# A change to a kernel

A Trainium2 kernel in Tile for eight cores. Each change is traced through the code before it is run; then its result is given, and at the end why.

## The inputs

From the reference program:

~~~python
D_MODEL = 2048
BATCH = 1
SEQ = 256
DEPTH = 1
GRID_W = 64
CTX_LEN = 256
EPS = 1e-6
MLA_HEADS = 8
MLA_NOPE = 128
MLA_ROPE = 64
MLA_V = 128
MLA_Q_RANK = 512
MLA_KV_RANK = 512
MLA_SCALE = (MLA_NOPE + MLA_ROPE) ** -0.5
ROPE_BASE = 10000.0
NA_HEADS = 4
NA_HEAD_DIM = 128
NA_KH = 8
NA_KW = 16
NA_SCALE = NA_HEAD_DIM ** -0.5
FN_GROUPS = 4
FN_CH = 128
MLA_WIDTH = MLA_HEADS * MLA_V
NA_WIDTH = NA_HEADS * NA_HEAD_DIM
FN_WIDTH = FN_GROUPS * FN_CH
MIX_WIDTH = MLA_WIDTH + NA_WIDTH + FN_WIDTH
IN_SPLITS = (MLA_Q_RANK, MLA_KV_RANK, MLA_ROPE, NA_WIDTH, NA_WIDTH, NA_WIDTH, FN_WIDTH)
IN_COLS = sum(IN_SPLITS)
D_FF = 5632
CONV_W = 3
Q_BLOCK = 128
kernel_name = 'hybrid_mla_natten_fnet_convffn_prefix'
_drawn_inputs = setup_float32
def setup_float32(seed: int = 0) -> dict:
    key = jax.random.key(0)
    ks = jax.random.split(key, 24)
    D = D_MODEL
    def nrm(k, shape, scale):
        return jax.random.normal(k, shape, jnp.float32) * scale
    return {
        'x': nrm(ks[0], (BATCH, SEQ, D), 1.0),
        'c': nrm(ks[1], (BATCH, D), 1.0),
        'ctx': nrm(ks[2], (BATCH, CTX_LEN, D), 1.0),
        'c_ctx': nrm(ks[3], (D,), 1.0),
        'w_mod': nrm(ks[4], (DEPTH, D, 6 * D), D ** -0.5),
        'b_mod': nrm(ks[5], (DEPTH, 6 * D), 0.02),
        'g_attn': 1.0 + nrm(ks[6], (DEPTH, D), 0.02),
        'g_ffn': 1.0 + nrm(ks[7], (DEPTH, D), 0.02),
        'w_in': nrm(ks[8], (DEPTH, D, IN_COLS), D ** -0.5),
        'g_q': 1.0 + nrm(ks[9], (DEPTH, MLA_Q_RANK), 0.02),
        'w_uq': nrm(ks[10], (DEPTH, MLA_Q_RANK, MLA_HEADS * (MLA_NOPE + MLA_ROPE)), MLA_Q_RANK ** -0.5),
        'g_kv': 1.0 + nrm(ks[11], (DEPTH, MLA_KV_RANK), 0.02),
        'w_ukv': nrm(ks[12], (DEPTH, MLA_KV_RANK, MLA_HEADS * (MLA_NOPE + MLA_V)), MLA_KV_RANK ** -0.5),
        'na_rpb': nrm(ks[13], (DEPTH, NA_HEADS, 2 * NA_KH - 1, 2 * NA_KW - 1), 0.1),
        'w_fnet': nrm(ks[14], (DEPTH, FN_GROUPS, FN_CH, FN_CH), FN_CH ** -0.5),
        'w_out': nrm(ks[15], (DEPTH, MIX_WIDTH, D), MIX_WIDTH ** -0.5),
        'w_up': nrm(ks[16], (DEPTH, D, 2 * D_FF), D ** -0.5),
        'conv_w': nrm(ks[17], (DEPTH, CONV_W, 2 * D_FF), CONV_W ** -0.5),
        'conv_b': nrm(ks[18], (DEPTH, 2 * D_FF), 0.02),
        'w_down': nrm(ks[19], (DEPTH, D_FF, D), D_FF ** -0.5),
        'g_final': 1.0 + nrm(ks[20], (D,), 0.02),
    }
def setup_float32(seed=0):
    import zlib
    import numpy as np
    out = dict(_drawn_inputs(seed))
    spreads = {}
    factors = {'g_attn': 8.0,
     'g_ffn': 3.832,
     'g_q': 8.0,
     'g_kv': 8.0,
     'na_rpb': 8.0,
     'conv_b': 4.87,
     'g_final': 2.891}
    for name, (base, spread) in spreads.items():
        noise = np.random.default_rng([zlib.crc32(name.encode()), seed]).standard_normal(out[name].shape)
        drawn = base * np.exp(spread * noise) if base else spread * noise
        out[name] = __import__('jax').numpy.asarray(drawn.astype(out[name].dtype))
    for name, factor in factors.items():
        out[name] = (out[name] * factor).astype(out[name].dtype)
    return out
def setup_inputs():
    return {k: jnp.asarray(v).astype(jnp.bfloat16) for k, v in setup_float32(0).items()}
~~~

## The kernel

This version passes the check below. Parts that the changes do not touch are left out, as marked.

~~~python
import math
import numpy as np
import ml_dtypes
import concourse.bass as bass
from concourse import mybir
from concourse.kernels.custom_comms.operand import DstId, remote_transfer
from concourse.libnrt import PhysicalAddress, get_dma_mask_from_physical, logical_to_physical_core_id
BF = mybir.dt.bfloat16
F32 = mybir.dt.float32
HF = mybir.dt.float16
U16 = mybir.dt.uint16
ACT = mybir.ActivationFunctionType
OP = mybir.AluOpType
AX = mybir.AxisListType
EPS = 1e-6
MLA_SCALE = (128 + 64) ** -0.5
NA_SCALE = 128 ** -0.5
CORES = ("core_a", "core_b", "hbm")
GROUPS = [list(range(8))]
NEG = -1e30
def input_shard_spec():
    return {
        "x": (None, None, CORES),
        "ctx": (None, None, CORES),
        "w_out": (None, None, CORES),
        "w_down": (None, None, CORES),
        "w_ukv": (None, None, CORES),
    }
def _constants():
# ... lines 30 to 36 left out
    big = np.concatenate([np.cos(ang), np.sin(ang), mask[::-1]], 1)
# ... lines 38 to 40 left out
    C = (np.cos(a2) * s).reshape(2, 128, 2, 128)
    S = (-np.sin(a2) * s).reshape(2, 128, 2, 128)
# ... lines 43 to 53 left out
def kernel(tc, ins, outs):
    nc = tc.nc
    out = outs[0]
    c_big, c_dft, c_rope = _constants()
    t_big = nc.inline_tensor(c_big, name="c_big")
    t_dft = nc.inline_tensor(c_dft, name="c_dft")
    t_rope = nc.inline_tensor(c_rope, name="c_rope")
    V, A, T, G, SP = nc.vector, nc.scalar, nc.tensor, nc.gpsimd, nc.sync
    sync_dep = mybir.DependencyInfo(mybir.DependencyClass.Sync, mybir.DependencyReason.DATA)
    with tc.sbuf_pool(name="ov", bufs=1) as ov, tc.sbuf_pool(name="wt", bufs=1) as wp, tc.sbuf_pool(name="sb", bufs=1) as sb, \
            tc.psum_pool(name="ps", bufs=8) as pp, \
            tc.manual_schedule(engines={mybir.EngineType.PE, mybir.EngineType.DVE, mybir.EngineType.Activation, mybir.EngineType.SP, mybir.EngineType.Pool}):
        def psum(dt=F32):
            return pp.tile([128, 512 if dt == F32 else 1024], dt, tag="bank", name="bank")
        def st(shape, dt, name):
            return sb.tile(shape, dt, name=name)
        stream = []
        def wdma(out_ap, in_ap, after=None, ahead=1150000):
            d = SP.dma_start(out=out_ap, in_=in_ap)
            if after is not None:
                tc.add_manual_dep(d.ins, after.ins.name, sync_dep, reason="exchange first")
            run = in_ap.shape[-1] * 2
            size = 2 * math.prod(in_ap.shape) * (1 if run >= 512 else 2)
            total = 0
            for prev, n in reversed(stream):
                total += n
                if total >= ahead:
                    tc.add_manual_dep(d.ins, prev.ins.name, sync_dep, reason="stream depth")
                    break
            stream.append((d, size))
            return d
        dummy = st([128, 1], F32, "dummy")
        V.memset(dummy[:], 0.0)
        def preload(func, in_ap):
            A.activation(out=dummy[0:in_ap.shape[0], :], in_=in_ap, func=func, scale=0.0)
        pid = SP.partition_id()
        head = pid // 2
        half = pid % 2
        preload(ACT.Silu, dummy[:])
        xc = ov.tile([128, 4, 256], BF, name="xc", offset=72 * 1024)
        A.dma_start(out=xc[:, 0:2, :], in_=ins["x"][0].rearrange("(t p) c -> p t c", p=128))
        A.dma_start(out=xc[:, 2:4, :], in_=ins["ctx"][0].rearrange("(t p) c -> p t c", p=128))
        cc_raw = st([128, 2, 16], BF, "cc_raw")
        A.dma_start(out=cc_raw[:, 0, :], in_=ins["c"][0].rearrange("(p k) -> p k", p=128))
        A.dma_start(out=cc_raw[:, 1, :], in_=ins["c_ctx"].rearrange("(p k) -> p k", p=128))
        big = st([128, 320], BF, "big")
        eye = st([128, 512], BF, "eye")
        V.memset(eye[:], 0.0)
        for i, (base, ch) in enumerate(((0, 1), (-127, 1))):
            e = eye[:, i * 128:i * 128 + 128]
            G.affine_select(out=e, in_=e, compare_op=OP.not_equal, fill=1.0, base=base, pattern=[[-1 if i == 0 else 1, 128]], channel_multiplier=ch)
        og = ov.tile([128, 8, 256], HF, name="og", offset=0)
        nfg = ov.tile([128, 2, 8, 128], HF, name="nfg", offset=4 * 1024)
        cg = ov.tile([128, 8, 2, 256], HF, name="cg", offset=8 * 1024)
        cst = st([128, 8, 2], F32, "cst")
        sst = st([128, 8, 4], F32, "sst")
        hT = ov.tile([128, 2, 8, 256], HF, name="hT", offset=16 * 1024 + 256)
        krq = st([128, 8, 4, 8], HF, "krq")
        krg = st([128, 8, 4, 8], HF, "krg")
        xg = st([128, 8, 516], BF, "xg")
        xsg = st([128, 8, 6], U16, "xsg")
        kvbA = ov.tile([128, 2, 512], HF, name="kvbA", offset=48 * 1024 + 256)
        kvbB = ov.tile([128, 384], HF, name="kvbB", offset=50 * 1024 + 256)
        def open_block(bufs, n):
            cm = tc.collective(replica_groups=GROUPS, shared_outs=bufs, sems=n)
            return cm, cm.__enter__()
        def bcast(cc, i, dst, src, repeat):
            cc.remote_dma_broadcast_einops(dst, src, remote_sem=cc.sems[i], repeat=repeat)
            cc.wait_inc(cc.sems[i], 16, acquire=[dst])
        def sends(cc, *steps):
            for arm in tc.SwitchCoreId([mybir.EngineType.Pool]):
                r = arm.logical % 8
                for i, plan, far, near in steps:
                    free, transfers, todo = 0xFFFF, [], []
                    for d, dst, src in plan(r):
                        to = logical_to_physical_core_id(arm.logical - r + d, arm.node_id_4, trn_type="TRN2")
                        mask = get_dma_mask_from_physical(int(arm) % 128, to)
                        todo.append((bin(mask).count("1"), mask, PhysicalAddress.from_phys(to, node_id=arm.node_id_4), dst, src))
                    for n, mask, pa, dst, src in sorted(todo, key=lambda e: e[0]):
                        mine = 0
                        for e in [e for e in range(16) if mask & free & 1 << e][:near if n == 16 else far]:
                            mine |= 1 << e
                        free &= ~mine
                        assert bin(mine).count("1") == (near if n == 16 else far)
                        transfers.append(remote_transfer(dst_ids=[DstId(rid=pa.rid, pnc=pa.pnc)], dma_engine_mask=mine,
                                                         remote_sem=cc.sems[i].sem, src=src, dst=dst))
                    if transfers:
                        cc.remote_dma_fused(transfers)
        blk1, cc1 = open_block([og[:], nfg[:], cg[:], cst[:], sst[:], hT[:], krq[:], krg[:], xg[:], xsg[:], kvbA[:], kvbB[:]], 14)
        prm = st([112, 128], BF, "prm")
        G.dma_start(out=prm[0:96, :], in_=ins["b_mod"][0].rearrange("(k p) -> k p", p=128))
        G.dma_start(out=prm[96:112, :], in_=ins["g_attn"][0].rearrange("(k p) -> k p", p=128))
        prm3 = st([24, 128], BF, "prm3")
        G.dma_start(out=prm3[0:4, :], in_=ins["g_q"][0].rearrange("(k p) -> k p", p=128))
        G.dma_start(out=prm3[4:8, :], in_=ins["g_kv"][0].rearrange("(k p) -> k p", p=128))
        G.dma_start(out=prm3[8:24, :], in_=ins["g_ffn"][0].rearrange("(k p) -> k p", p=128))
        ident, flip = eye[:, 0:128], eye[:, 128:256]
        cosc, sinc, maskc = big[:, 0:128], big[:, 128:256], big[:, 256:320]
        vpid = V.partition_id()
        vhalf = vpid % 2
        thalf = T.partition_id() % 2
        wm = ins["w_mod"][0].rearrange("(p k) (ch c) -> p k ch c", p=128, ch=6)
        wmod = {}
        for ch in (0, 1):
            wmod[ch] = ov.tile([128, 16, 256], BF, name=f"wmod{ch}", offset=(56 + 8 * ch) * 1024)
        for ch in (2, 4, 3, 5):
            wmod[ch] = wp.tile([128, 16, 256], BF, name=f"wmod{ch}", tag="wmodl", bufs=3)
        def ld_mod(ch, after=None, part=(0, 1), n=2, ahead=1150000):
            for kh in part:
                ks = slice(kh * 16 // n, (kh + 1) * 16 // n)
                wdma(wmod[ch][:, ks], wm[:, ks, ch, bass.ds(pid * 256, 256)], after=after, ahead=ahead)
        ld_mod(1)
        ld_mod(0)
        wi = ins["w_in"][0].rearrange("(k p) c -> p k c", p=128)
        def w_in_tile(name, off, col, n=256):
            w = ov.tile([128, 16, n], BF, name=name, offset=off)
            def half_load(kh, after=None):
                wdma(w[:, kh * 8:kh * 8 + 8, :], wi[:, kh * 8:kh * 8 + 8, col], after=after)
            return w, half_load
        w_low, ld_low = w_in_tile("w_low", 24 * 1024 + 256, bass.ds(head * 256, 256))
        w_a, ld_a = w_in_tile("w_a", 32 * 1024 + 256, bass.ds(pid // 4 * 256 + head % 2 * 512 + 1600, 256))
        w_b, ld_b = w_in_tile("w_b", 40 * 1024 + 256, bass.ds(pid // 4 * 256 + head % 2 * 1536 + 1088, 256))
        w_kro = st([128, 2, 64], BF, "w_kro")
        rope = st([128, 2, 2, 64], HF, "rope")
        ld_low(0)
        wdma(w_kro[:], ins["w_in"][0][bass.ds(pid * 256, 256), 1024:1088].rearrange("(t p) c -> p t c", p=128))
        wdma(rope[:].rearrange("p a b c -> p (a b c)"), t_rope[:, :])
        ld_low(1)
        sqd = ov.tile([128, 4, 256], BF, name="sqd", offset=78 * 1024)
        ssp = st([128, 4], F32, "ssp")
        for tt in (0, 1):
            V.scalar_tensor_tensor(out=sqd[:, tt], in0=xc[:, tt], scalar=1.0, in1=xc[:, tt], op0=OP.mult, op1=OP.mult,
                                   accum_out=ssp[:, tt:tt + 1])
        for tt in (2, 3):
# ... lines 188 to 204 left out
        V.memset(epsb[:], EPS)
        def rsqrt_mean(dst, ss, n, shape, name):
            sq_ = st(shape, F32, name + "_sq")
            A.activation(out=sq_[:], in_=ss, func=ACT.Sqrt, bias=epsb[0:shape[0], :], scale=1.0 / n)
            V.reciprocal(out=dst, in_=sq_[:])
        bcast(cc1, 0, sst[:], ssp[:], "R p f -> S p R f")
        w_uq = wp.tile([128, 4, 256], BF, name="w_uq")
        w_ukv = wp.tile([128, 4, 256], BF, name="w_ukv")
        def mod_cols(p, chs):
            for ch in chs:
                for t in range(2):
                    i = (ch * 2 + t) * 2
                    for k in range(16):
                        T.matmul(p[:, i:i + 2], lhsT=wmod[ch][:, k, t * 128:t * 128 + 128], rhs=cs[:, k, :],
                                 start=k == 0, stop=k == 15)
# ... lines 220 to 223 left out
        def mod0(kh):
            for t in range(2):
                for k in range(kh * 8, kh * 8 + 8):
                    T.matmul(pm0[t][:, 0:2], lhsT=wmod[0][:, k, t * 128:t * 128 + 128], rhs=cs[:, k, :], start=k == 0, stop=k == 15)
        ss0 = st([128, 4], F32, "ss0")
        V.tensor_reduce(out=ss0[:], in_=sst[:].rearrange("p s t -> p t s"), axis=AX.X, op=OP.add)
        rs0 = st([128, 4], F32, "rs0")
        rsqrt_mean(rs0[:], ss0[:], 2048, [128, 4], "rs0")
# ... lines 232 to 237 left out
        xn = ov.tile([128, 4, 256], HF, name="xn", offset=74 * 1024)
        for tt in range(4):
            V.tensor_scalar(out=xn[:, tt], in0=xc[:, tt], scalar1=rs0[:, tt:tt + 1], scalar2=None, op0=OP.mult)
        for v in range(2):
            for t in range(2):
# ... lines 243 to 245 left out
        V.tensor_copy(prmT[:], pt[:, 0:112])
        V.tensor_copy(bown[:], prmT[:, 0:96].rearrange("p (ch k) -> p ch k", ch=6)[:, :, bass.ds(vpid * 2, 2)])
        V.tensor_copy(gao[:], prmT[:, bass.ds(vpid * 2 + 96, 2)])
        m1 = st([128, 2, 2, 2], F32, "m1")
        A1 = st([128, 2, 2], F32, "A1")
        V.tensor_tensor(out=m1[:, 1], in0=pm1[:, 4:8].rearrange("p (t v) -> p t v", t=2),
                        in1=bown[:, 1, :].unsqueeze(2).to_broadcast([128, 2, 2]), op=OP.add)
        V.scalar_tensor_tensor(out=A1[:], in0=m1[:, 1], scalar=1.0, in1=gao[:].unsqueeze(2).to_broadcast([128, 2, 2]),
                               op0=OP.add, op1=OP.mult)
        mod0(1)
        pxr = psum(BF)
# ... lines 257 to 260 left out
        for t in range(2):
            V.tensor_scalar(out=m1[:, 0, t], in0=pm0[t][:, 0:2], scalar1=bown[:, 0, t:t + 1], scalar2=None, op0=OP.add)
        hown = ov.tile([128, 2, 8, 256], HF, name="hown", offset=76 * 1024)
        for t in range(2):
            V.tensor_scalar(out=hown[:, t, 0], in0=pxt[0][:, t * 256:t * 256 + 256], scalar1=A1[:, t, 0:1],
                            scalar2=m1[:, 0, t, 0:1], op0=OP.mult, op1=OP.add)
            A.activation(out=hown[:, t, 1], in_=pxt[1][:, t * 256:t * 256 + 256], func=ACT.Identity,
                         scale=A1[:, t, 1:2], bias=m1[:, 0, t, 1:2])
            for v in range(2):
                hi = V.tensor_copy(hown[:, t, 2 + v:8:2], hown[:, t, v].unsqueeze(1).to_broadcast([128, 3, 256]))
            cc1.remote_dma_broadcast_einops(hT[:, t], hown[:, t], remote_sem=cc1.sems[1 + t], rearrange="R p S f -> S p R f")
            cc1.wait_inc(cc1.sems[1 + t], 16, acquire=[hT[:, t]])
        A.copy(out=xsT[:].rearrange("p t c -> p (t c)"), in_=pxr[:, 0:512])
        def h_all(k):
            return hT[:, k % 2, k // 2, :]
        KS = list(range(0, 16, 2)) + list(range(1, 16, 2))
        wdma(w_ukv[:], ins["w_ukv"][0].rearrange("(k p) c -> p k c", p=128), after=hi)
        wdma(w_uq[:], ins["w_uq"][0].rearrange("(k p) c -> p k c", p=128)[:, :, bass.ds(head * 384 + half * 128, 256)])
        w_fn = st([128, 128], BF, "w_fn")
        dft = st([128, 2, 2, 128], BF, "dft")
        nabr = st([128, 157], BF, "nabr")
        rpb = ins["na_rpb"].rearrange("d h a b -> (d h a b)")
        for q in range(2):
            o = rpb[bass.ds(head * 465 - half * 62 + (6 + q) * 31 - 48, 64)]
            SP.dma_start(out=nabr[q * 64:q * 64 + 64], in_=bass.AP(tensor=o.tensor, offset=o.offset, ap=[[1, 64], [1, 157]]))
        wdma(big[:], t_big[:, :])
        ld_a(0)
        wdma(w_fn[:], ins["w_fnet"][0].rearrange("g c d -> (g c) d")[bass.ds(head * 128, 128), :])
        T.transpose(pt[:, 128:152], prm3[:], ident[0:24, 0:24])
        prmT3 = st([128, 24], F32, "prmT3")
        V.tensor_copy(prmT3[:], pt[:, 128:152])
        gown = st([128, 2], F32, "gown")
        V.tensor_copy(gown[:], prmT3[:, bass.ds(vpid // 2 * 2, 2)])
        gfo = st([128, 2], F32, "gfo")
        V.tensor_copy(gfo[:], prmT3[:, bass.ds(vpid * 2 + 8, 2)])
        pw = psum()
        def warm(n):
            for _ in range(n):
                T.matmul(pw[:], lhsT=ident, rhs=eye[:], start=True, stop=True)
        warm(5)
        def rope_nat(dst, pv, tab, t1, t2):
            V.tensor_tensor(out=t1, in0=pv, in1=tab[0], op=OP.mult)
            sv, rv, tv = [z.rearrange("p t (a b c) -> p t a b c", a=2, b=2) for z in (pv, tab[1], t2)]
            for b in range(2):
                V.tensor_tensor(out=tv[:, :, :, b, :], in0=sv[:, :, :, 1 - b, :], in1=rv[:, :, :, b, :], op=OP.mult)
            if dst is not None:
                V.tensor_tensor(out=dst, in0=t1, in1=t2, op=OP.add)
        pkr = psum()
        for tt in range(4):
            for t in range(2):
                T.matmul(pkr[:, tt * 64:tt * 64 + 64], lhsT=hown[:, t, tt // 2, tt % 2 * 128:tt % 2 * 128 + 128], rhs=w_kro[:, t, :],
                         start=t == 0, stop=t == 1)
        krp = st([128, 8, 4, 8], HF, "krp")
        kt1 = st([128, 2, 2, 64], F32, "kt1")
        pkv = pkr[:, 0:256].rearrange("p (t c) -> p t c", t=4)
        rope_nat(None, pkv[:, 0:2], (rope[:, 0], rope[:, 1]), kt1[:, 0], kt1[:, 1])
        krpv = krp[:].rearrange("p s t d -> p t s d")
        V.tensor_tensor(out=krpv[:, 0:2], in0=kt1[:, 0].rearrange("p t (s d) -> p t s d", s=8),
                        in1=kt1[:, 1].rearrange("p t (s d) -> p t s d", s=8), op=OP.add)
        V.tensor_copy(krpv[:, 2:4], pkv[:, 2:4].rearrange("p t (s d) -> p t s d", s=8))
        cc1.remote_dma_broadcast_einops(krq[:].rearrange("p s t d -> p s (t d)"), krp[:].rearrange("p s t d -> p s (t d)"),
                                        remote_sem=cc1.sems[13], rearrange="R p S f -> S p R f")
        cc1.wait_inc(cc1.sems[13], 16, acquire=[krq[:]])
        warm(2)
        pl = [psum(), psum()]
        for k in KS:
            for m in range(2):
                T.matmul(pl[m][:, 0:256], lhsT=w_low[:, k, m * 128:m * 128 + 128], rhs=h_all(k), start=k == KS[0], stop=k == KS[-1])
        low = st([128, 2, 256], HF, "low")
        lst = st([128, 2], F32, "lst")
        V.tensor_scalar(out=low[:, 0], in0=pl[0][:, 0:256], scalar1=gown[:, 0:1], scalar2=None, op0=OP.mult)
        A.mul(out=low[:, 1], in_=pl[1][:, 0:256], mul=gown[:, 1:2])
        lowsq = st([128, 2, 256], HF, "lowsq")
# ... lines 334 to 336 left out
        with nc.allow_low_precision("sum of eight"):
            V.tensor_reduce(out=krs[:], in_=krq[:].rearrange("p r t d -> p (t d) r"), axis=AX.X, op=OP.add)
        bcast(cc1, 4, krg[:].rearrange("p r t d -> p r (t d)"), krs[:], "R p f -> S p R f")
        bcast(cc1, 3, cg[:], low[:], "R p m f -> S p R m f")
        warm(4)
        pst = psum()
        for tt in range(2):
            for m in range(2):
                T.matmul(pst[:, tt:tt + 1], lhsT=lowsq[:, m, tt * 128:tt * 128 + 128], rhs=onesh[:, 0:1], start=m == 0, stop=m == 1)
        lowi = V.tensor_copy(lst[:], pst[:, 0:2])
        bcast(cc1, 9, cst[:], lst[:], "R p f -> S p R f")
        gpid = G.partition_id()
        prm2 = st([88, 64], BF, "prm2")
        for r0, src in ((0, ins["conv_w"][0]), (66, ins["conv_b"])):
            n = src.shape[0]
            for g in range(2):
                for v in range(n):
                    G.dma_start(out=prm2[r0 + v * 22 + g * 11:r0 + v * 22 + g * 11 + 11, :],
                                 in_=src[v, bass.ds(gpid * 704 + g * 5632, 704)].rearrange("(k p) -> k p", p=64))
        gfr = st([1, 256], BF, "gfr")
        G.dma_start(out=gfr[:], in_=ins["g_final"].rearrange("(a c) -> a c", a=1)[:, bass.ds(gpid * 256, 256)])
        nab = st([128, 4, 64], BF, "nab")
        rows = nabr[:]
        rows = bass.AP(tensor=rows.tensor, offset=rows.offset, ap=[rows.ap[0], [31, 4], [1, 64]])
        V.scalar_tensor_tensor(out=nab[:], in0=rows, scalar=1.0 / NA_SCALE, in1=maskc.unsqueeze(1).to_broadcast([128, 4, 64]),
                               op0=OP.mult, op1=OP.add)
        ld_a(1, after=lowi)
        ld_b(0)
        ld_b(1)
        w_out = ov.tile([128, 16, 256], BF, name="w_out", offset=101 * 1024)
        wo = ins["w_out"][0].rearrange("(k p) c -> p k c", p=128)
        for kh in range(2):
            wdma(w_out[:, kh * 8:kh * 8 + 8], wo[:, kh * 8:kh * 8 + 8])
        wu = ins["w_up"][0].rearrange("(k p) c -> p k c", p=128)
        w_up = ov.tile([128, 16, 1408], BF, name="w_up", offset=56 * 1024)
        def ld_up(gv, c0, cn, n, after=None, part=None, ahead=1150000):
            for kh in part or range(n):
                ks = slice(kh, 16, n)
                wdma(w_up[:, ks, gv * 704 + c0:gv * 704 + c0 + cn],
                     wu[:, ks, bass.ds(pid * 704 + gv * 5632 + c0, cn)], after=after, ahead=ahead)
        pa = psum()
        def a_mm(lo, hi_):
            for k in range(lo, hi_):
                for m in range(2):
                    T.matmul(pa[:, m * 256:m * 256 + 256], lhsT=w_a[:, k, m * 128:m * 128 + 128], rhs=h_all(k), start=k + m == 0, stop=k + m == 16)
        warm(3)
        a_mm(0, 8)
        krn = st([128, 4, 64], HF, "krn")
        V.tensor_copy(krn[:].rearrange("p t (s d) -> p t s d", s=8), krg[:].rearrange("p s t d -> p t s d"))
        pk2 = psum(HF)
        for h in range(2):
            T.transpose(pk2[:, h * 128:h * 128 + 128], krn[:, 2 * h:2 * h + 2, :].rearrange("p t f -> p (t f)"), identh[:])
        for q in range(2):
            pr = slice(q * 64, q * 64 + 64)
            V.tensor_copy(krT[pr].rearrange("p (h q c) -> p h q c", h=2, q=2)[:, :, q, :],
                          pk2[pr, 0:256].rearrange("p (h c) -> p h c", h=2))
        na_kT, vT, na_qT, fT = kvbA[:, 0, :], kvbA[:, 1, :], kvbB[:, 0:128], kvbB[:, 128:384]
        ssq = st([128, 6], F32, "ssq")
        V.tensor_reduce(out=ssq[:, 0:2], in_=cst[:, 0:4:2, :].rearrange("p s t -> p t s"), axis=AX.X, op=OP.add)
        V.tensor_reduce(out=ssq[:, 2:6].rearrange("p (v t) -> p v t", v=2), in_=cst[:, 4:8, :].rearrange("p (i v) t -> p v t i", v=2), axis=AX.X, op=OP.add)
        rqk = st([128, 6], F32, "rqk")
        rsqrt_mean(rqk[:], ssq[:], 512, [128, 6], "rqk")
        sq_sc = st([128, 2], F32, "sq_sc")
        V.tensor_scalar(out=sq_sc[:], in0=rqk[:, 0:2], scalar1=MLA_SCALE, scalar2=None, op0=OP.mult)
        last = {}
        def softmax_m(ps_in, scale_ap, scale_f, name):
            mx = st([128, 1], F32, name + "mx")
            last.setdefault("max", V.tensor_reduce(out=mx[:], in_=ps_in, axis=AX.X, op=OP.max))
            nb = st([128, 1], F32, name + "nb")
            if scale_ap is not None:
                V.tensor_scalar(out=nb[:], in0=mx[:], scalar1=scale_ap, scalar2=-1.0, op0=OP.mult, op1=OP.mult)
            else:
                V.tensor_scalar(out=nb[:], in0=mx[:], scalar1=-scale_f, scalar2=None, op0=OP.mult)
            return nb
        def softmax_e(ps_in, scale_ap, scale_f, name, nb):
            e = sb.tile([128, 512], HF, name="sme", tag="sme", bufs=3)
            l = st([128, 1], F32, name + "l")
            last["exp"] = A.activation(out=e[:], in_=ps_in, func=ACT.Exp, scale=scale_ap if scale_ap is not None else scale_f, bias=nb[:], accum_out=l[:])
            return e, l, name
        def softmax_a(*a):
            return softmax_e(*a, softmax_m(*a))
        def softmax_b(e, l, name):
            rl = st([128, 1], F32, name + "rl")
            V.reciprocal(out=rl[:], in_=l[:])
            pn = sb.tile([128, 512], HF, name="smp", tag="smp", bufs=2)
            last["p"] = V.tensor_scalar(out=pn[:], in0=e[:], scalar1=rl[:], scalar2=None, op0=OP.mult)
            return pn
        def p_transpose(pn, dstT):
            ptp = psum(HF)
            for kt in range(4):
                T.transpose(ptp[:, kt * 128:kt * 128 + 128], pn[:, kt * 128:kt * 128 + 128], identh[:])
            return lambda: V.tensor_copy(dstT, ptp[:, 0:512].rearrange("p (k c) -> p k c", k=4))
        kvn = st([128, 4, 256], HF, "kvn")
        for tp in range(2):
            p = psum()
            pv = p[:].rearrange("p (t c) -> p t c", t=2)
            for ti in range(2):
                tt = tp * 2 + ti
                for k in range(4):
                    T.matmul(pv[:, ti, :], lhsT=cg[:, 4 + k // 2 * 2 + tp, k % 2, ti * 128:ti * 128 + 128], rhs=w_ukv[:, k, :],
                             start=k == 0, stop=k == 3)
            for ti in range(2):
# ... lines 439 to 442 left out
        for tt in range(2):
            for k in range(4):
                T.matmul(pv[:, tt, 0:192], lhsT=cg[:, k // 2 * 2, k % 2, tt * 128:tt * 128 + 128], rhs=w_uq[:, k, bass.ds(thalf * 64, 192)],
                         start=k == 0, stop=k == 3)
        ptk = psum(HF)
# ... lines 448 to 456 left out
        rope_nat(None, pv[:, :, 128:192], (rope[:, 0], rope[:, 1]), qt1[:], qt2[:])
        V.tensor_tensor(out=qn[:, :, 128:256].rearrange("p t (d c) -> p t d c", d=2), in0=qt1[:].unsqueeze(2).to_broadcast([128, 2, 2, 64]),
                        in1=qt2[:].unsqueeze(2).to_broadcast([128, 2, 2, 64]), op=OP.add)
        a_mm(8, 12)
        ptq = psum(HF)
# ... lines 462 to 468 left out
        p = psum()
        T.matmul(p[:, 0:128], lhsT=cosc, rhs=w_fn[:], start=True, stop=True)
        T.matmul(p[:, 128:256], lhsT=sinc, rhs=w_fn[:], start=True, stop=True)
        gfn = st([128, 256], HF, "gfn")
        A.copy(out=gfn[:], in_=p[:, 0:256])
        a_mm(12, 16)
        kvs = st([128, 512], HF, "kvs")
        A.copy(out=kvs[:], in_=pa[:])
        def kv_plan(r):
            return [(r // 4 * 4 + 2 * m + q, kvbA[:, r // 2 % 2, r % 2 * 256:r % 2 * 256 + 256], kvs[:, m * 256:m * 256 + 256])
                    for m in range(2) for q in range(2)]
        sends(cc1, (10, kv_plan, 0, 4))
        cc1.wait_inc(cc1.sems[10], 16, acquire=[kvbA[:]])
        pms = []
        for tt in range(2):
            p = psum()
            T.matmul(p[:], lhsT=qT[:, tt * 128:tt * 128 + 128], rhs=kT[:], start=True, stop=False)
            T.matmul(p[:], lhsT=qrT[:, tt * 128:tt * 128 + 128], rhs=krT[:], start=False, stop=True)
            pms.append(p)
        pqf = [psum(), psum()]
        for k in range(16):
            for m in range(2):
                T.matmul(pqf[m][:, 0:256], lhsT=w_b[:, k, m * 128:m * 128 + 128], rhs=h_all(k), start=k == 0, stop=k == 15)
        mla_m = [softmax_m(pms[tt][:], sq_sc[:, tt:tt + 1], None, f"mla{tt}") for tt in range(2)]
        mla_s = [softmax_e(pms[tt][:], sq_sc[:, tt:tt + 1], None, f"mla{tt}", mla_m[tt]) for tt in range(2)]
        ld_mod(2, after=last["max"], part=(0,), n=4)
        wdma(dft[:].rearrange("p a b c -> p (a b c)"), t_dft.rearrange("h p f -> (h p) f")[bass.ds(half * 128, 128), :])
        ld_mod(2, part=(1,), n=4)
        ld_mod(2, after=last["exp"], part=(2, 3), n=4)
        ld_mod(4, part=(0,), n=8)
        mp = [softmax_b(*mla_s[tt]) for tt in range(2)]
        pT = st([128, 4, 256], HF, "pT")
        qfs = st([128, 512], HF, "qfs")
        A.copy(out=qfs[:, 0:256], in_=pqf[0][:, 0:256])
        kb = V.tensor_copy(qfs[:, 256:512], pqf[1][:, 0:256])
        def qf_plan(r):
            if r % 2:
                return []
            return [(r // 4 * 4 + 2 * m + q, *((kvbB[:, 0:128], qfs[:, m * 256 + q * 128:m * 256 + q * 128 + 128]) if r // 2 % 2 == 0 else
                                               (kvbB[:, 128:384], qfs[:, m * 256:m * 256 + 256])))
                    for m in range(2) for q in range(2)]
        sends(cc1, (11, qf_plan, 0, 4))
        cc1.wait_inc(cc1.sems[11], 8, acquire=[kvbB[:]])
        ld_mod(4, after=kb, part=(1, 2), n=8)
        cps = [p_transpose(mp[tt], pT[:, :, tt * 128:tt * 128 + 128]) for tt in range(2)]
        ptv = psum(HF)
        for t4 in range(4):
            T.transpose(ptv[:, t4 * 128:t4 * 128 + 128], vT[:, t4 * 128:t4 * 128 + 128], identh[:])
        po = psum()
        omsg = st([128, 256], HF, "omsg")
        for tt in range(2):
            cps[tt]()
            for kt in range(4):
                T.matmul(po[:, tt * 128:tt * 128 + 128], lhsT=kvn[:, kt, 128:256], rhs=pT[:, kt, tt * 128:tt * 128 + 128],
                         start=kt == 0, stop=kt == 3)
        oi = A.copy(out=omsg[:], in_=po[:, 0:256])
        bcast(cc1, 6, og[:], omsg[:], "R p f -> S p R f")
        ld_mod(4, after=oi, part=(3,), n=8)
        ld_mod(4, part=(2, 3), n=4)
        pn = psum()
        T.matmul(pn[:, 0:256], lhsT=flip, rhs=nab[:].rearrange("p a k -> p (a k)"), start=True, stop=False)
        T.matmul(pn[:, 0:256], lhsT=na_qT, rhs=na_kT[:, 0:256], start=False, stop=True)
        T.matmul(pn[:, 256:512], lhsT=na_qT, rhs=na_kT[:, 256:512], start=True, stop=True)
        p = psum()
        for lb in range(2):
            T.matmul(p[:, lb * 256:lb * 256 + 256], lhsT=fT[:, lb * 128:lb * 128 + 128], rhs=gfn[:], start=True, stop=True)
        pm2 = psum()
        na_m = softmax_m(pn[:], None, NA_SCALE, "na")
        na_s = softmax_e(pn[:], None, NA_SCALE, "na", na_m)
        na_v = st([128, 4, 128], HF, "na_v")
        V.tensor_copy(na_v[:].rearrange("p a b -> p (a b)"), ptv[:, 0:512])
        Hf = st([128, 2, 2, 128], HF, "Hf")
        A.copy(out=Hf[:].rearrange("p a b c -> p (a b c)"), in_=p[:])
        na_p = softmax_b(*na_s)
        ld_mod(3, after=last["p"], n=8, part=(0, 1, 2))
        mod_cols(pm2, (2,))
        p = psum(BF)
# ... lines 546 to 553 left out
        cws = st([128, 11], F32, "cws")
        V.tensor_tensor(out=cws[:], in0=cvp[:, 0], in1=cvp[:, 1], op=OP.add)
        V.tensor_tensor(out=cws[:], in0=cws[:], in1=cvp[:, 2], op=OP.add)
        p = psum()
        gfb = st([128, 256], F32, "gfb")
        T.matmul(p[:, 0:256], lhsT=onesb[0:1, :], rhs=gfr[:], start=True, stop=True)
        A.copy(out=gfb[:], in_=p[:, 0:256])
        warm(4)
        npT = st([128, 4, 128], HF, "npT")
        p_transpose(na_p, npT[:])()
        po2 = psum()
        for i, (lb, c) in enumerate([(0, 0), (1, 0), (0, 1), (1, 1)]):
            T.matmul(po2[:, 128:256], lhsT=Hf[:, lb, c, :], rhs=dft[:, c, lb, :], start=i == 0, stop=i == 3)
        for kt in range(4):
            T.matmul(po2[:, 0:128], lhsT=na_v[:, kt, :], rhs=npT[:, kt, :], start=kt == 0, stop=kt == 3)
        nfmsg = st([128, 2, 128], HF, "nfmsg")
        ni = V.tensor_copy(nfmsg[:].rearrange("p a b -> p (a b)"), po2[:, 0:256])
        bcast(cc1, 5, nfg[:], nfmsg[:], "R p a f -> S p a R f")
        ld_mod(3, after=ni, n=8, part=(3,))
        ld_mod(3, n=4, part=(2, 3))
        ld_up(0, 0, 256, 4, part=(0,))
# ... lines 575 to 593 left out
        V.tensor_tensor(out=m2[:, 0:2], in0=pm2v[:, 0:2], in1=bown[:, 2, :], op=OP.add)
        V.tensor_tensor(out=m2[:, 4:6], in0=pm2v[:, 4:6], in1=bown[:, 4, :], op=OP.add)
        V.scalar_tensor_tensor(out=A2[:], in0=m2[:, 4:6], scalar=1.0, in1=gfo[:], op0=OP.add, op1=OP.mult)
# ... lines 597 to 619 left out
        ld_up(0, 0, 256, 4, after=xi, part=(2,))
        ld_up(0, 0, 256, 4, after=xf, part=(1, 3))
# ... lines 622 to 629 left out
        w_dn = ov.tile([128, 5, 8, 256], BF, name="w_dn", offset=24 * 1024)
        w_dh = ov.tile([64, 8, 256], BF, name="w_dh", offset=44 * 1024)
        ld_mod(5, ahead=2200000)
        def ld_dn(j, after=None):
            if j == 5:
                wdma(w_dh[:], wd[:, 640:704, :].rearrange("s p c -> p s c"), after=after, ahead=3000000)
                return
            for h in range(2):
                wdma(w_dn[:, j, 4 * h:4 * h + 4], wd[4 * h:4 * h + 4, j * 128:j * 128 + 128, :].rearrange("s p c -> p s c"),
                     after=after, ahead=1050000 if j < 3 else 3000000)
# ... lines 640 to 642 left out
        V.tensor_reduce(out=ss1[:], in_=xgst.rearrange("p s t -> p t s"), axis=AX.X, op=OP.add)
# ... lines 644 to 652 left out
        V.tensor_tensor(out=dgs[:, 1], in0=dgv, in1=dgs[:, 0], op=OP.subtract)
        blk1.__exit__(None, None, None)
        w_mix = ov.tile([128, 16, 128], BF, name="w_mix", offset=48 * 1024)
        actg = ov.tile([128, 5, 8, 256], BF, name="actg", offset=0 * 1024)
        actm = ov.tile([64, 8, 256], BF, name="actm", offset=20 * 1024)
        ygt = [ov.tile([128, 8, 256], BF, name=f"yg{tt}", offset=101 * 1024 + tt * 4096) for tt in range(2)]
# ... lines 659 to 674 left out
        def up_a(j, p):
            P = sb.tile([128, 258], F32, name="P", tag="P", bufs=3)
            bb = sb.tile([128, 1], F32, name="bb", tag="bb", bufs=3)
            V.scalar_tensor_tensor(out=bb[:], in0=p[:, 256:257], scalar=cws[:, j:j + 1], in1=cvp[:, 3, j:j + 1], op0=OP.mult, op1=OP.add)
            V.tensor_tensor(out=P[:, 1:257], in0=p[:, 0:256], in1=rsb[:], op=OP.mult)
            A.mul(out=P[:, 0:258:257], in_=p[:, 256:257].to_broadcast([128, 2]), mul=-1.0)
            u = sb.tile([128, 256], F32, name="u", tag="u", bufs=6)
            A.activation(out=u[:], in_=P[:, 1:257], func=ACT.Identity, scale=cvp[:, 1, j:j + 1], bias=bb[:])
            return P, u
        def up_b(j, P, u):
# ... lines 685 to 687 left out
            if j < 5 or j == 10:
                sg = ov.tile([128, 256], F32, name=f"sg{j}", offset=(52 + {4: 0, 10: 1}.get(j, j)) * 1024)
# ... lines 690 to 696 left out
        def gate(j, sg, vv, n):
            if j < 5:
                am = sb.tile([128, 256], BF, name="am", tag="am", bufs=3)
                m = (V if j >= 2 else G).tensor_tensor(out=am[:], in0=sg[:], in1=vv, op=OP.mult)
                if j == 0:
                    tc.add_manual_dep(m.ins, last_up.ins.name, sync_dep, reason="weights first")
# ... lines 703 to 717 left out
        def stage_a():
            jj, p = pend.pop(0)
            mid.append((jj, *up_a(jj, p)))
# ... lines 721 to 755 left out
        V.tensor_tensor(out=gt2[:], in0=pm3[:, 20:24].rearrange("p (a b) -> p a b", b=2)[:, :, 0], in1=bown[:, 5, :], op=OP.add)
# ... lines 757 to 763 left out
        V.tensor_tensor(out=dg2s[:, 1], in0=dgv, in1=dg2s[:, 0], op=OP.subtract)
        preload(ACT.Sqrt, us[9][:, 0:1])
        def down_mms(pd, tt, j):
            for s in range(8):
                if j < 5:
                    l, r = actg[:, j, s, tt * 128:tt * 128 + 128], w_dn[:, j, s, :]
                else:
                    l, r = actm[:, s, tt * 128:tt * 128 + 128], w_dh[:, s, :]
                T.matmul(pd[:, 0:256], lhsT=l, rhs=r, start=(j == 0 and s == 0), stop=(j == 4 and s == 7))
        yo = ov.tile([128, 2, 2048], BF, name="yo", offset=64 * 1024)
        rs2 = {}
        def finish(pd, tt):
            x2 = ov.tile([128, 256], F32, name=f"x2{tt}", offset=72 * 1024 + tt * 1024)
            yf = ov.tile([128, 256], F32, name=f"yf{tt}", offset=78 * 1024 + tt * 1024)
            ymsg = ov.tile([128, 256], BF, name=f"ymsg{tt}", offset=74 * 1024 + tt * 1024)
            x2q = ov.tile([128, 256], BF, name=f"x2q{tt}", offset=81 * 1024 + tt * 512)
            x2s = st([128, 1], F32, f"x2s{tt}")
            V.tensor_tensor(out=yf[:], in0=pd[:, 0:256], in1=gt2b[:], op=OP.mult)
            V.tensor_tensor(out=x2[:], in0=yf[:], in1=x1n[:, tt], op=OP.add)
            V.tensor_tensor(out=ymsg[:], in0=x2[:], in1=gfb[:], op=OP.mult)
            A.activation(out=x2q[:], in_=x2[:], func=ACT.Square, accum_out=x2s[:])
            bcast(cc2, 8 + tt, ysg[:, tt], x2s[:], "R p f -> S p R f")
            bcast(cc2, 6 + tt, ygt[tt][:], ymsg[:], "R p f -> S p R f")
        def stat(tt):
            ss2 = st([128, 1], F32, f"ss2{tt}")
            V.tensor_reduce(out=ss2[:], in_=ysg[:, tt].rearrange("p s t -> p t s"), axis=AX.X, op=OP.add)
            rs2[tt] = st([128, 1], F32, f"rs2{tt}")
            rsqrt_mean(rs2[tt][:], ss2[:], 2048, [128, 1], f"rs2{tt}")
        def store(tt):
            yov = yo[:, tt].rearrange("p (r c) -> p r c", r=8)
            A.mul(out=yov[:, 6:8], in_=ygt[tt][:, 6:8], mul=rs2[tt][:])
            for lo in (0, 2, 4):
                V.tensor_scalar(out=yov[:, lo:lo + 2], in0=ygt[tt][:, lo:lo + 2], scalar1=rs2[tt][:], scalar2=None, op0=OP.mult)
            for lo, hi_ in ((0, 2), (2, 4), (4, 8)):
                SP.dma_start(out=out[0, tt * 128:tt * 128 + 128, lo * 256:hi_ * 256], in_=yo[:, tt, lo * 256:hi_ * 256])
# ... lines 799 to 820 left out
~~~

## The check

Each version is built for the chip and then run in the instruction-level simulator with its race detector on. The run must end, and the outputs must be finite and agree with the reference within bounds. A version can fail by a data race, a semaphore race, a deadlock, NaN or inf, wrong values, a read of memory that it has not written, or a refusal by the build. The simulator fills memory that was never written with NaN and refuses most reads of bytes that still belong to an earlier tile. Tile gives a tile its slot at its first write; tiles of one tag take their slots in the order in which the code first writes them, while other ready work may be reordered; a deadlock over slots is found when the kernel is built.

## Change 1, to the kernel above

~~~diff
--- before.py
+++ after.py
@@ -107,13 +107,13 @@
         cg = ov.tile([128, 8, 2, 256], HF, name="cg", offset=8 * 1024)
         cst = st([128, 8, 2], F32, "cst")
         sst = st([128, 8, 4], F32, "sst")
-        hT = ov.tile([128, 2, 8, 256], HF, name="hT", offset=16 * 1024 + 256)
+        hT = ov.tile([128, 3, 8, 256], HF, name="hT", offset=16 * 1024 + 256)
         krq = st([128, 8, 4, 8], HF, "krq")
         krg = st([128, 8, 4, 8], HF, "krg")
         xg = st([128, 8, 516], BF, "xg")
         xsg = st([128, 8, 6], U16, "xsg")
         kvbA = ov.tile([128, 2, 512], HF, name="kvbA", offset=48 * 1024 + 256)
-        kvbB = ov.tile([128, 384], HF, name="kvbB", offset=50 * 1024 + 256)
+        kvbB = ov.tile([128, 2, 384], HF, name="kvbB", offset=50 * 1024 + 256)
         def open_block(bufs, n):
             cm = tc.collective(replica_groups=GROUPS, shared_outs=bufs, sems=n)
             return cm, cm.__enter__()
@@ -123,7 +123,7 @@
         def sends(cc, *steps):
             for arm in tc.SwitchCoreId([mybir.EngineType.Pool]):
                 r = arm.logical % 8
-                for i, plan, far, near in steps:
+                for i, plan, far, near, *arrive in steps:
                     free, transfers, todo = 0xFFFF, [], []
                     for d, dst, src in plan(r):
                         to = logical_to_physical_core_id(arm.logical - r + d, arm.node_id_4, trn_type="TRN2")
@@ -139,7 +139,9 @@
                                                          remote_sem=cc.sems[i].sem, src=src, dst=dst))
                     if transfers:
                         cc.remote_dma_fused(transfers)
-        blk1, cc1 = open_block([og[:], nfg[:], cg[:], cst[:], sst[:], hT[:], krq[:], krg[:], xg[:], xsg[:], kvbA[:], kvbB[:]], 14)
+                    for inc, dst in arrive[0](r) if arrive else ():
+                        cc.wait_inc(cc.sems[i], inc, acquire=[dst])
+        blk1, cc1 = open_block([og[:], nfg[:], cg[:], cst[:], sst[:], hT[:], krq[:], krg[:], xg[:], xsg[:], kvbA[:], kvbB[:]], 15)
         prm = st([112, 128], BF, "prm")
         G.dma_start(out=prm[0:96, :], in_=ins["b_mod"][0].rearrange("(k p) -> k p", p=128))
         G.dma_start(out=prm[96:112, :], in_=ins["g_attn"][0].rearrange("(k p) -> k p", p=128))
@@ -170,9 +172,10 @@
             def half_load(kh, after=None):
                 wdma(w[:, kh * 8:kh * 8 + 8, :], wi[:, kh * 8:kh * 8 + 8, col], after=after)
             return w, half_load
-        w_low, ld_low = w_in_tile("w_low", 24 * 1024 + 256, bass.ds(head * 256, 256))
-        w_a, ld_a = w_in_tile("w_a", 32 * 1024 + 256, bass.ds(pid // 4 * 256 + head % 2 * 512 + 1600, 256))
-        w_b, ld_b = w_in_tile("w_b", 40 * 1024 + 256, bass.ds(pid // 4 * 256 + head % 2 * 1536 + 1088, 256))
+        w_low, ld_low = w_in_tile("w_low", 28 * 1024 + 256, bass.ds(head * 256, 256))
+        w_a, ld_a = w_in_tile("w_a", 36 * 1024 + 256, bass.ds(pid // 4 * 256 + head % 2 * 512 + 1600, 256))
+        w_b = ov.tile([128, 8, 256], BF, name="w_b", offset=44 * 1024 + 256)
+        wit = ins["w_in"][0].rearrange("(s t p) c -> p s t c", t=2, p=128)[:, :, bass.ds(1 - half, 1), bass.ds(pid // 4 * 256 + head % 2 * 1536 + 1088, 256)]
         w_kro = st([128, 2, 64], BF, "w_kro")
         rope = st([128, 2, 2, 64], HF, "rope")
         ld_low(0)
@@ -283,9 +286,7 @@
         for q in range(2):
             o = rpb[bass.ds(head * 465 - half * 62 + (6 + q) * 31 - 48, 64)]
             SP.dma_start(out=nabr[q * 64:q * 64 + 64], in_=bass.AP(tensor=o.tensor, offset=o.offset, ap=[[1, 64], [1, 157]]))
-        wdma(big[:], t_big[:, :])
         ld_a(0)
-        wdma(w_fn[:], ins["w_fnet"][0].rearrange("g c d -> (g c) d")[bass.ds(head * 128, 128), :])
         T.transpose(pt[:, 128:152], prm3[:], ident[0:24, 0:24])
         prmT3 = st([128, 24], F32, "prmT3")
         V.tensor_copy(prmT3[:], pt[:, 128:152])
@@ -321,6 +322,8 @@
         cc1.remote_dma_broadcast_einops(krq[:].rearrange("p s t d -> p s (t d)"), krp[:].rearrange("p s t d -> p s (t d)"),
                                         remote_sem=cc1.sems[13], rearrange="R p S f -> S p R f")
         cc1.wait_inc(cc1.sems[13], 16, acquire=[krq[:]])
+        sends(cc1, (14, lambda r: [(d, hT[:, 2, r], hown[:, 0, 0]) for d in (1, 3, 5, 7)], 4, 4,
+                    lambda r: [(32, hT[:, 2])] if r % 2 else []))
         warm(2)
         pl = [psum(), psum()]
         for k in KS:
@@ -355,14 +358,10 @@
                                  in_=src[v, bass.ds(gpid * 704 + g * 5632, 704)].rearrange("(k p) -> k p", p=64))
         gfr = st([1, 256], BF, "gfr")
         G.dma_start(out=gfr[:], in_=ins["g_final"].rearrange("(a c) -> a c", a=1)[:, bass.ds(gpid * 256, 256)])
-        nab = st([128, 4, 64], BF, "nab")
-        rows = nabr[:]
-        rows = bass.AP(tensor=rows.tensor, offset=rows.offset, ap=[rows.ap[0], [31, 4], [1, 64]])
-        V.scalar_tensor_tensor(out=nab[:], in0=rows, scalar=1.0 / NA_SCALE, in1=maskc.unsqueeze(1).to_broadcast([128, 4, 64]),
-                               op0=OP.mult, op1=OP.add)
-        ld_a(1, after=lowi)
-        ld_b(0)
-        ld_b(1)
+        wdma(big[:], t_big[:, :], after=lowi)
+        ld_a(1)
+        wdma(w_b[:], wit[:, :, 0])
+        wdma(w_fn[:], ins["w_fnet"][0].rearrange("g c d -> (g c) d")[bass.ds(head * 128, 128), :])
         w_out = ov.tile([128, 16, 256], BF, name="w_out", offset=101 * 1024)
         wo = ins["w_out"][0].rearrange("(k p) c -> p k c", p=128)
         for kh in range(2):
@@ -390,7 +389,7 @@
             pr = slice(q * 64, q * 64 + 64)
             V.tensor_copy(krT[pr].rearrange("p (h q c) -> p h q c", h=2, q=2)[:, :, q, :],
                           pk2[pr, 0:256].rearrange("p (h c) -> p h c", h=2))
-        na_kT, vT, na_qT, fT = kvbA[:, 0, :], kvbA[:, 1, :], kvbB[:, 0:128], kvbB[:, 128:384]
+        na_kT, vT = kvbA[:, 0, :], kvbA[:, 1, :]
         ssq = st([128, 6], F32, "ssq")
         V.tensor_reduce(out=ssq[:, 0:2], in_=cst[:, 0:4:2, :].rearrange("p s t -> p t s"), axis=AX.X, op=OP.add)
         V.tensor_reduce(out=ssq[:, 2:6].rearrange("p (v t) -> p v t", v=2), in_=cst[:, 4:8, :].rearrange("p (i v) t -> p v t i", v=2), axis=AX.X, op=OP.add)
@@ -398,6 +397,11 @@
         rsqrt_mean(rqk[:], ssq[:], 512, [128, 6], "rqk")
         sq_sc = st([128, 2], F32, "sq_sc")
         V.tensor_scalar(out=sq_sc[:], in0=rqk[:, 0:2], scalar1=MLA_SCALE, scalar2=None, op0=OP.mult)
+        nab = st([128, 4, 64], BF, "nab")
+        rows = nabr[:]
+        rows = bass.AP(tensor=rows.tensor, offset=rows.offset, ap=[rows.ap[0], [31, 4], [1, 64]])
+        V.scalar_tensor_tensor(out=nab[:], in0=rows, scalar=1.0 / NA_SCALE, in1=maskc.unsqueeze(1).to_broadcast([128, 4, 64]),
+                               op0=OP.mult, op1=OP.add)
         last = {}
         def softmax_m(ps_in, scale_ap, scale_f, name):
             mx = st([128, 1], F32, name + "mx")
@@ -486,9 +490,9 @@
             T.matmul(p[:], lhsT=qrT[:, tt * 128:tt * 128 + 128], rhs=krT[:], start=False, stop=True)
             pms.append(p)
         pqf = [psum(), psum()]
-        for k in range(16):
+        for k in range(8):
             for m in range(2):
-                T.matmul(pqf[m][:, 0:256], lhsT=w_b[:, k, m * 128:m * 128 + 128], rhs=h_all(k), start=k == 0, stop=k == 15)
+                T.matmul(pqf[m][:, 0:256], lhsT=w_b[:, k, m * 128:m * 128 + 128], rhs=hT[:, bass.ds(thalf + 1, 1), k, :], start=k == 0, stop=k == 7)
         mla_m = [softmax_m(pms[tt][:], sq_sc[:, tt:tt + 1], None, f"mla{tt}") for tt in range(2)]
         mla_s = [softmax_e(pms[tt][:], sq_sc[:, tt:tt + 1], None, f"mla{tt}", mla_m[tt]) for tt in range(2)]
         ld_mod(2, after=last["max"], part=(0,), n=4)
@@ -502,13 +506,11 @@
         A.copy(out=qfs[:, 0:256], in_=pqf[0][:, 0:256])
         kb = V.tensor_copy(qfs[:, 256:512], pqf[1][:, 0:256])
         def qf_plan(r):
-            if r % 2:
-                return []
-            return [(r // 4 * 4 + 2 * m + q, *((kvbB[:, 0:128], qfs[:, m * 256 + q * 128:m * 256 + q * 128 + 128]) if r // 2 % 2 == 0 else
-                                               (kvbB[:, 128:384], qfs[:, m * 256:m * 256 + 256])))
+            return [(r // 4 * 4 + 2 * m + q, *((kvbB[:, r % 2, 0:128], qfs[:, m * 256 + q * 128:m * 256 + q * 128 + 128]) if r // 2 % 2 == 0 else
+                                               (kvbB[:, r % 2, 128:384], qfs[:, m * 256:m * 256 + 256])))
                     for m in range(2) for q in range(2)]
         sends(cc1, (11, qf_plan, 0, 4))
-        cc1.wait_inc(cc1.sems[11], 8, acquire=[kvbB[:]])
+        cc1.wait_inc(cc1.sems[11], 16, acquire=[kvbB[:]])
         ld_mod(4, after=kb, part=(1, 2), n=8)
         cps = [p_transpose(mp[tt], pT[:, :, tt * 128:tt * 128 + 128]) for tt in range(2)]
         ptv = psum(HF)
@@ -527,11 +529,14 @@
         ld_mod(4, part=(2, 3), n=4)
         pn = psum()
         T.matmul(pn[:, 0:256], lhsT=flip, rhs=nab[:].rearrange("p a k -> p (a k)"), start=True, stop=False)
-        T.matmul(pn[:, 0:256], lhsT=na_qT, rhs=na_kT[:, 0:256], start=False, stop=True)
-        T.matmul(pn[:, 256:512], lhsT=na_qT, rhs=na_kT[:, 256:512], start=True, stop=True)
+        for i in range(2):
+            T.matmul(pn[:, 0:256], lhsT=kvbB[:, i, 0:128], rhs=na_kT[:, 0:256], start=False, stop=i == 1)
+        for i in range(2):
+            T.matmul(pn[:, 256:512], lhsT=kvbB[:, i, 0:128], rhs=na_kT[:, 256:512], start=i == 0, stop=i == 1)
         p = psum()
         for lb in range(2):
-            T.matmul(p[:, lb * 256:lb * 256 + 256], lhsT=fT[:, lb * 128:lb * 128 + 128], rhs=gfn[:], start=True, stop=True)
+            for i in range(2):
+                T.matmul(p[:, lb * 256:lb * 256 + 256], lhsT=kvbB[:, i, 128 + lb * 128:256 + lb * 128], rhs=gfn[:], start=i == 0, stop=i == 1)
         pm2 = psum()
         na_m = softmax_m(pn[:], None, NA_SCALE, "na")
         na_s = softmax_e(pn[:], None, NA_SCALE, "na", na_m)
~~~

### Trace

**1. The diff, hunk by hunk.**
- `hT` grows from `[128, 2, 8, 256]` to `[128, 3, 8, 256]`. `kvbB` grows to `[128, 2, 384]`. Both are in `shared_outs`.
- `sends` takes an optional `arrive` function and calls `cc.wait_inc` inside the arm. The block has 15 semaphores.
- `w_low` and `w_a` move up 4 KiB. `w_b` halves to `[128, 8, 256]` and is loaded from `wit`, indexed by `1 - half`.
- The loads of `big` and `w_fn` move later.
- A new send on semaphore 14 carries `hown[:, 0, 0]` into `hT[:, 2, r]` of cores 1, 3, 5, 7.
- `nab` moves below `sq_sc`; `ld_b` goes.
- The names `na_qT` and `fT` go.
- The `pqf` loop runs 8 trips with a register-selected plane of `hT`.
- `qf_plan` sends from every core; the wait goes from 8 to 16.
- The `pn` and Hf products accumulate over `kvbB[:, 0]` and `kvbB[:, 1]`.

**2. Addresses.** One plane of `hT` is 8·256·2 = 4096 bytes, so `hT` spans 16640 to 28928.
- `w_low` starts at 28·1024+256 = 28928 and ends at 37120.
- `w_a` spans 37120 to 45312.
- `w_b` is 4096 bytes and ends at 49408, where `kvbA` starts. `kvbA` ends at 51456.
- `kvbB` is 1536 bytes and ends at 52992, below the first `sg` at 53248.

No two of these live tiles meet.

**3. Later tiles over the same bytes.** `w_dn` starts at 24576 and now covers plane 2 of `hT`. Before, it covered the last 256 bytes of the old `hT`, so the same pair of tiles already had an overlap to order. Plane 2's last readers are the `pqf` matmuls. The `ld_dn` calls are left out. `w_mix` (49152 to 53248) is created after `blk1.__exit__` and covers `kvbB`, whose readers are all earlier.

**4. What plane 2 must hold.** The `hT` broadcast gives core S the slice `hown[:, t, S]`. The copy `hown[:, t, 2 + v:8:2]` fills even S with v = 0 (x) and odd S with v = 1 (ctx). An even core's plane 1 is therefore x with t = 1, while an odd core has no x at all. The new send supplies sender r's `hown[:, 0, 0]`, which is x with t = 0, as block r. Source and destination are both `[128, 256]` fp16.

**5. Do weights and activations pair up?** Old index k stood for block k // 2 and t = k % 2, with weight rows k·128. `"(s t p) c -> p s t c"` gives row s·256 + t·128 + p.
- Even core: `1 - half` = 1, so t = 1 rows; `thalf + 1` = 1, so plane 1. At k = 0 both are rows 128 to 255; at k = 7 both are rows 1920 to 2047.
- Odd core: `1 - half` = 0, so t = 0 rows; plane 2 holds t = 0. At k = 3 both are rows 768 to 895.

The column expression uses `pid // 4` and `head % 2`, equal within a pair. The two partial products cover all 2048 rows once.

**6. Semaphore 14.** What does one transfer add? For semaphore 10, four senders reach each core with 4 engines each, against a wait of 16; the old semaphore 11 had two senders and a wait of 8. So one transfer adds its engine count. Now eight senders reach each odd core with 4 engines: 32, the value in `[(32, hT[:, 2])]`. Even cores receive nothing and return `[]`. Index 14 is within 15 and no printed line shares it.

**7. Engine masks.** A sender has four targets of 4 engines, exactly the 16 bits of `free`. Narrow masks go first by the sort. Semaphore 10 uses `far` = 0 and still collects 16, so targets in the same group of four have full masks. The two targets across the groups need eight distinct engines from their masks. Those mask values are not printed, so the `assert` cannot be computed here; it holds if the cross-group masks offer eight bits between them.

**8. Can the wait inside an arm deadlock?** In each arm the send precedes the wait. The send needs `hown`, which depends on semaphore 0 traffic only. Any earlier wait, such as semaphore 13, is likewise met by sends placed before it on every core. An odd Pool queue held here delays its semaphore 4 broadcast, but all eight semaphore 14 sends come before that point. No cycle follows. Whether `wait_inc` keeps a build-time count across arms is not printed; its argument is an increment.

**9. Is the PE read ordered after arrival?** `acquire=[hT[:, 2]]` marks the plane as produced in the odd arms, and the `pqf` read follows in program order. The register index cannot be resolved at build time, so the read must be ordered against both planes. An even core at run time addresses plane 1 only, so its unwritten plane 2 is not read.

**10. The operand shape.** `hT[:, bass.ds(thalf + 1, 1), k, :]` is `[128, 1, 256]` against an output of `[128, 256]`. The partitions come from dim 0 and the moving size is 256, within 512. The `w_uq` matmul already takes a register slice on this engine. A rank check in the builder is not visible.

**11. `hown` as a late source.** `w_up` covers 57344 to 102400, hence `hown` at 77824 to 86016. Its first load comes after `ni`, far down the code, and the new send names `hown` as its `src`, so the overwrite has a tracked reader. The earlier broadcasts of `hown` face the same overwrite. Source completion for a fused transfer inside an arm is the less exercised part.

**12. `big`, `w_fn`, `nab`.** `big` is loaded after `lowi`, ahead of `nab` and of the `cosc` and `sinc` matmuls. `w_fn` is loaded before those matmuls too. `nab` is written before the `flip` matmul. `lowi` is a vector copy ahead of `nab` on that queue and needs none of the moved loads. The `big` DMA therefore does not wait for anything behind `nab`.

**13. Semaphore 11.** Every core now sends four transfers inside its group of four. Core 5 receives from 4, 5, 6 and 7: 4·4 = 16, as waited. Senders 4 and 5 (`r // 2 % 2 == 0`) fill `kvbB[:, 0, 0:128]` and `kvbB[:, 1, 0:128]`; 6 and 7 fill `128:384` of both planes. All bytes are written and no two writers meet.

**14. PSUM accumulation.** In `pn`, `flip` starts columns 0:256; both partials add, and the second stops. Then 256:512 starts at i = 0. The Trainium skill says a first-flagged matmul clears the written bits of the whole 2 KiB bank but not the data. Columns 0:256 are finished by then, so their sum stays. At i = 1 the bits of 256:512 are set and it adds. The Hf product closes each `lb` before the next starts. Query and Fourier input enter linearly, after plain copies, so summed partials equal the old products apart from fp16 rounding.

**15. Weighing.** Row pairing, counts, addresses and accumulation all agree. What remains is unseen: the cross-group masks, `wait_inc` inside an arm, and the size-1 dim in the matmul operand. The riskiest new access is the odd cores' read of `hT[:, 2]`; `lambda r: [(32, hT[:, 2])] if r % 2 else []` closes it with the exact count. The forecast is a pass.

Verdict before the run: it passes the check (chance of passing: 72 in 100).

### Result

The version passed the check.

## Why change 1 passed

A near version read memory that it had not written, or went out of bounds:

~~~text
concourse.bass_interp.WorkerFailure: Worker process crashed during simulation: 1 (exit code 1), 3 (exit code 1), 4 (exit code 1), 5 (exit code 1), 6 (exit code 1), 7 (exit code 1)
Worker 1 raised RuntimeError: Attempt to read data for sbuf tensor big_119 (id: 9) accessed memory that's uninitialized
(The other workers' errors are in this exception's `raised`, and on stderr.)
~~~

From that version to this one:

~~~diff
--- before.py
+++ after.py
@@ -359,9 +359,4 @@
         gfr = st([1, 256], BF, "gfr")
         G.dma_start(out=gfr[:], in_=ins["g_final"].rearrange("(a c) -> a c", a=1)[:, bass.ds(gpid * 256, 256)])
-        nab = st([128, 4, 64], BF, "nab")
-        rows = nabr[:]
-        rows = bass.AP(tensor=rows.tensor, offset=rows.offset, ap=[rows.ap[0], [31, 4], [1, 64]])
-        V.scalar_tensor_tensor(out=nab[:], in0=rows, scalar=1.0 / NA_SCALE, in1=maskc.unsqueeze(1).to_broadcast([128, 4, 64]),
-                               op0=OP.mult, op1=OP.add)
         wdma(big[:], t_big[:, :], after=lowi)
         ld_a(1)
@@ -403,4 +398,9 @@
         sq_sc = st([128, 2], F32, "sq_sc")
         V.tensor_scalar(out=sq_sc[:], in0=rqk[:, 0:2], scalar1=MLA_SCALE, scalar2=None, op0=OP.mult)
+        nab = st([128, 4, 64], BF, "nab")
+        rows = nabr[:]
+        rows = bass.AP(tensor=rows.tensor, offset=rows.offset, ap=[rows.ap[0], [31, 4], [1, 64]])
+        V.scalar_tensor_tensor(out=nab[:], in0=rows, scalar=1.0 / NA_SCALE, in1=maskc.unsqueeze(1).to_broadcast([128, 4, 64]),
+                               op0=OP.mult, op1=OP.add)
         last = {}
         def softmax_m(ps_in, scale_ap, scale_f, name):
~~~

The easiest place to break was the late load of `big`. `maskc` is `big[:, 256:320]`, and `nab` reads it. In the near version the `nab` block stood directly before `wdma(big[:], t_big[:, :], after=lowi)`, so its read came in program order before any write of `big`. Tile takes dependencies from the order in which the code is written, so that read had no producer. The message says the same: a read of `big_119` "accessed memory that's uninitialized". The differing lines only move `nab` below `sq_sc`, after the load. The other readers, the `cosc` and `sinc` matmuls and the `flip` matmul through `nab`, also stand after it.

The exchange holds as well. Eight senders with 4 engines each give an odd core 32, matching `[(32, hT[:, 2])]`. `cc.wait_inc` executes nothing by itself; it makes this core's later access to `hT[:, 2]` wait, and a dependent after the join waits for the largest count of the arms. The join pads the even arms, which announce none. So the `pqf` read through `bass.ds(thalf + 1, 1)` is ordered on every core. `wit` with `1 - half` pairs the t = 1 rows with plane 1 and the t = 0 rows with plane 2. `kvbB` gets 4·4 = 16 per core, as waited.

On a chip. No chip run of this version is shown, and a pass in the simulator leaves that open.

The trace in hindsight. Step 12 decided it: `big` is loaded before `nab` is written, the line where the near version failed. False in step 8: "an odd Pool queue held here delays its semaphore 4 broadcast". `cc.wait_inc` holds no engine by default, so nothing is held; the finding of no cycle stands. Step 9 reached the right order without the rule for a dependent after the join. Step 7 rested on unprinted masks; the build passed, so the `assert` held. Its condition, eight bits between the cross-group masks, is too weak: each target needs four bits of its own mask that earlier picks left free. The run also settles the doubts of steps 8 and 10 on counts across arms and on the size-1 dimension, for build and simulator. Step 3 could not see the `ld_dn` calls; the run showed no fault there.

To carry over. When a load is moved later in a Tile kernel, list every reader of that tile, through its aliases such as `maskc`, and check that each still stands after the load in the code.
